# Transformer block: pooling and gated recurrence mixer, conv-gated feed-forward, two layer norms

A Trainium2 kernel in Tile, and a series of changes to it. Each change is traced through the code, then its result is given.

The kernel projects x by column tiles into PSUM units of tag "u", with every fp32 operand split into a high and a low float32r part and three matmuls per product. Four recurrent heads, four pooling groups and four gates are generators in `sides`; `pump` issues their steps between projection matmuls according to a model clock, and flags in `done` hold a step back until the tiles it shares are free. The mixed result is split into `bh` and `bl`, projected by `w_out`, added to the scaled x and normalized. A gated feed-forward with a three-tap convolution follows, with `down` adding row blocks into the `z` tiles and normalizing them into `out`. Dependencies between engines follow the order in which the code issues accesses to a tile.

## The inputs

The reference program's inputs, by name, type and shape:

~~~text
x: float32 [1, 1024, 1024]
w_in: float32 [1, 1024, 2560]
pool_w: float32 [1, 4, 128, 128]
pool_scale: float32 [1, 512]
hgrn_lb: float32 [2, 512]
hgrn_gnorm: float32 [1, 128]
w_out: float32 [1, 1024, 1024]
ln1_g: float32 [1, 1024]
ln1_b: float32 [1, 1024]
w_up: float32 [1, 1024, 5632]
conv_w: float32 [1, 3, 5632]
conv_b: float32 [1, 5632]
w_down: float32 [1, 2816, 1024]
ln2_g: float32 [1, 1024]
ln2_b: float32 [1, 1024]
~~~

## The kernel

This version passes the check below.

~~~python
from contextlib import ExitStack
import numpy as np
import concourse.bass as bass
import concourse.tile as tile
from concourse import mybir
from concourse._compat import with_exitstack
F32 = mybir.dt.float32
F32R = mybir.dt.float32r
U8 = mybir.dt.uint8
BF16 = mybir.dt.bfloat16
AF = mybir.ActivationFunctionType
ALU = mybir.AluOpType
AX = mybir.AxisListType
P = 128
T = 1024
D = 1024
KT = D // P
NH = 4
CW = 512
NC = T // P
NL = 7
DFF = 2816
NF = DFF // P
GRP = (2,) * 9 + (4,)
ALPHA = 2.0 ** 0.25
LN_EPS = 1e-5
RMS_EPS = 1e-6
PK_LB, PK_PS, PK_CW, PK_CB, PK_IC = 0, 8, 12, 12 + 6 * NF, 12 + 8 * NF
PK_GN = PK_IC + 64
PK_N = PK_GN + 1
SCRATCH = 1024
SPLIT = 5
SPREAD = (1, 3, 5, 6)
WARM = 16
GAPS = (6, 0.8, 5, 2.5, 4.0, 2.5, 9)
@with_exitstack
def block_kernel(ctx: ExitStack, tc: tile.TileContext, x, xT, w_ct, w_i, pool_w, w_out, w_up, w_down, pk, rows, masks, ident, out):
    nc = tc.nc
    V, A, G, PE = nc.vector, nc.scalar, nc.gpsimd, nc.tensor
    const = ctx.enter_context(tc.tile_pool(name="const", bufs=1))
    lnp = ctx.enter_context(tc.tile_pool(name="lnp", bufs=1))
    small = ctx.enter_context(tc.tile_pool(name="small", bufs=4))
    rawp = ctx.enter_context(tc.tile_pool(name="rawp", bufs=3))
    big = ctx.enter_context(tc.tile_pool(name="big", bufs=1))
    wp = ctx.enter_context(tc.tile_pool(name="wp", bufs=5))
    ps = ctx.enter_context(tc.tile_pool(name="ps", bufs=4, space=bass.MemoryType.PSUM))
    def unit():
        return ps.tile([P, 1024], F32, tag="u", name="u")
    def raw(src, pieces=1):
        r = rawp.tile([P, 1024], F32, tag="raw", name="raw")
        c = 1024 // pieces
        for i in range(pieces):
            nc.sync.dma_start(out=r[:, i * c:(i + 1) * c], in_=src[:, i * c:(i + 1) * c])
        return r
    def split(r, h, l):
        A.activation(out=h, in_=r, func=AF.Copy)
        V.tensor_tensor(out=l, in0=r, in1=h.bitcast(F32), op=ALU.subtract)
    def wpair():
        return wp.tile([P, 1024], F32R, tag="wh", name="wh"), wp.tile([P, 1024], F32R, tag="wl", name="wl")
    def weight(src, pieces=1):
        r = raw(src, pieces)
        h, l = wpair()
        c = 1024 // pieces
        for i in range(pieces):
            s = slice(i * c, (i + 1) * c)
            split(r[:, s], h[:, s], l[:, s])
        return h, l
    halves, whole = [slice(0, 512), slice(512, 1024)], slice(0, 1024)
    def mm3(o, ah, al, bh, bl, start, stop):
        PE.matmul(o, lhsT=ah, rhs=bh, start=start, stop=False)
        PE.matmul(o, lhsT=ah, rhs=bl, start=False, stop=False)
        PE.matmul(o, lhsT=al, rhs=bh, start=False, stop=stop)
    clock = [0.0]
    sides = []
    def tick(us):
        clock[0] += us
    def side(gen):
        sides.append([clock[0], gen])
    def pump(drain=False):
        while True:
            due = [s for s in sides if drain or s[0] <= clock[0]]
            if not due:
                return
            s = min(due, key=lambda e: e[0])
            try:
                s[0] = max(s[0], clock[0]) + next(s[1])
            except StopIteration:
                sides.remove(s)
    pkt = const.tile([P, PK_N], F32, name="pkt")
    identt = const.tile([P, P], F32, name="identt")
    onest = const.tile([P, P], F32R, name="onest")
    maskt = const.tile([P, NL, 512], U8, name="maskt")
    lbt = const.tile([P, 2, NH], F32, name="lbt")
    epst = const.tile([P, 2], F32, name="epst")
    bh = big.tile([P, KT, T], F32R, name="bh")
    bl = big.tile([P, KT, T], F32R, name="bl")
    hgp = tc.tile_pool(name="hgp", bufs=1)
    hg = hgp.__enter__()
    sets = [[hg.tile([P, 1024], F32, name=f"hg{i}_{j}") for j in range(5)] for i in range(2)]
    kmt = [lnp.tile([P, 1024], F32, tag=n, name=f"km{n}") for n in "gb"]
    yo = [hg.tile([P, 1024], F32, name=f"yo{j}") for j in range(NH)]
    vt = [hg.tile([P, 2, CW], F32, name=f"vt{j}") for j in range(4)]
    def proj_c(u, w, k, n):
        ns = slice(n * 512, (n + 1) * 512)
        ks = slice(k * P, (k + 1) * P)
        mm3(u[:, ns], w[0][:, ks], w[1][:, ks], bh[:, k, ns], bl[:, k, ns], k == 0, k == KT - 1)
    def proj_tile(w, k_outer=False):
        u = unit()
        kn = [(k, n) for k in range(KT) for n in range(2)] if k_outer else [(k, n) for n in range(2) for k in range(KT)]
        for k, n in kn:
            proj_c(u, w, k, n)
            tick(0.65)
            pump()
        return u
    def proj_i(ws):
        for tp in range(4):
            u = unit()
            for hf in range(2):
                ts = slice((2 * tp + hf) * P, (2 * tp + hf + 1) * P)
                o = u[:, hf * 512:(hf + 1) * 512]
                for k in range(KT):
                    ks = slice((k % 2) * 512, (k % 2 + 1) * 512)
                    wh, wl = ws[k // 2]
                    mm3(o, bh[:, k, ts], bl[:, k, ts], wh[:, ks], wl[:, ks], k == 0, k == KT - 1)
                    tick(0.65)
                    pump()
            A.activation(out=vt[tp], in_=u.rearrange("p (a b) -> p a b", a=2), func=AF.Copy)
            done.add(("v", tp))
    done = set()
    def col(c):
        return c // 2 * P + c % 2 * 512
    def vchunk(c, hs):
        j = c // 2 + c % 2 * 4
        return vt[j // 2][:, j % 2, hs]
    def view(t, off, *dims):
        return bass.AP(tensor=t.tensor, offset=off, ap=[[1024, P], *dims])
    def natural(ap, e):
        v = ap.rearrange("p (q e t) -> p q e t", e=2, t=P)[:, :, e, :]
        return v[:, :, ::-1] if e else v
    def stored(ap, e):
        return ap[:, e * 512:(e + 1) * 512].rearrange("p (q t) -> p q t", t=P)
    sumh, suml = (hg.tile([P, 1024], F32R, name=n) for n in ("sumh", "suml"))
    def sums_split(v):
        while "sum" in done:
            yield 0.5
        done.add("sum")
        split(v, sumh, suml)
    def sums():
        done.remove("sum")
        u = unit()
        for n in range(2):
            PE.matmul(u[:, halves[n]], lhsT=onest, rhs=sumh[:, halves[n]], start=True, stop=False)
            PE.matmul(u[:, halves[n]], lhsT=onest, rhs=suml[:, halves[n]], start=False, stop=True)
        tick(0.9)
        return u
    def hgrn_head(h, uf, uq):
        while h >= 2 and ("o", h - 2) not in done:
            yield 0.5
        F, K, Q, QF, sc = sets[h % 2]
        A.activation(out=F, in_=uf, func=AF.Sigmoid)
        V.tensor_scalar(out=F, in0=F, scalar1=lbt[:, 1, h:h + 1], scalar2=lbt[:, 0, h:h + 1], op0=ALU.mult, op1=ALU.add)
        V.tensor_scalar(out=K, in0=F, scalar1=-1.0, scalar2=1.0, op0=ALU.mult, op1=ALU.add)
        A.activation(out=Q, in_=uq, func=AF.Sigmoid)
        V.tensor_tensor(out=Q, in0=uq, in1=Q, op=ALU.mult)
        V.tensor_tensor(out=QF, in0=Q, in1=F, op=ALU.mult)
        V.tensor_tensor(out=Q, in0=Q, in1=K, op=ALU.mult)
        G.memset(sc, 0.0)
        yield GAPS[0] if h else GAPS[6]
        for lv in range(NL):
            hh = 1 << lv
            nb = 256 // hh
            def first(t, run=1, n=None):
                return view(t, 0, [512 + hh, 2], [2 * hh, nb], [run, n or hh])
            def second(t, run=1, n=None):
                return view(t, hh, [512 - hh, 2], [2 * hh, nb], [run, n or hh])
            km = kmt[h % 2][:, halves[lv % 2]]
            A.activation(out=km.rearrange("p (b o t) -> p o b t", o=2, t=hh), in_=first(K), func=AF.Copy)
            yield GAPS[1]
            ul = unit()
            for p in range(4):
                PE.matmul(ul[:, p * P:(p + 1) * P], lhsT=km[:, p * P:(p + 1) * P],
                          rhs=view(QF, p * P + hh, [2 * hh, 64 // hh], [512 - hh, 2], [1, hh]), start=True, stop=True)
            tick(0.9)
            if lv == 0:
                yield from sums_split(Q)
            if lv == 2:
                ud = sums()
                V.copy_predicated(out=sc.rearrange("p (o c) -> p o c", o=2),
                                  mask=maskt[:, 0:1, :].broadcast_to([P, 2, 512]),
                                  data=ud.rearrange("p (o c) -> p o c", o=2))
            V.tensor_tensor(out=first(K), in0=first(K), in1=second(F, 0), op=ALU.mult)
            V.tensor_tensor(out=second(QF), in0=second(QF), in1=first(F, 0), op=ALU.mult)
            o_t = "p (b o t) -> p o b t"
            V.copy_predicated(out=second(sc), mask=maskt[:, lv, :].rearrange(o_t, o=2, t=hh), data=ul[:, :512].rearrange(o_t, o=2, t=hh))
            V.tensor_tensor(out=view(F, 0, [512, 2], [2 * hh, nb]), in0=first(F, 1, 1).squeeze(3), in1=second(F, 1, 1).squeeze(3), op=ALU.mult)
            yield GAPS[2]
        while ("v", 3) not in done:
            yield 1.0
        hs = slice(h * P, (h + 1) * P)
        ut = unit()
        for c in range(NC - 1):
            PE.transpose(out=ut[:, c * P:(c + 1) * P], in_=K[:, col(c):col(c) + P], identity=identt)
        tick(1.0)
        KTr = Q
        A.activation(out=KTr[:, :7 * P], in_=ut[:, :7 * P], func=AF.Copy)
        yield GAPS[3]
        up = unit()
        for c in range(NC - 1):
            PE.matmul(up[:, c * P:(c + 1) * P], lhsT=KTr[:, c * P:(c + 1) * P], rhs=vchunk(c, hs), start=True, stop=True)
        tick(1.5)
        S = K
        V.tensor_copy(out=S[:, 0:P], in_=up[:, 0:P])
        for c in range(1, NC - 1):
            cs = slice(c * P, (c + 1) * P)
            V.scalar_tensor_tensor(out=S[:, cs], in0=S[:, (c - 1) * P:c * P], scalar=F[:, col(c):col(c) + 1], in1=up[:, cs], op0=ALU.mult, op1=ALU.add)
        yield GAPS[4]
        uo = unit()
        for c in range(NC):
            cs = slice(col(c), col(c) + P)
            PE.matmul(uo[:, cs], lhsT=vchunk(c, hs), rhs=sc[:, cs], start=True, stop=c == 0)
            if c:
                PE.matmul(uo[:, cs], lhsT=S[:, (c - 1) * P:c * P], rhs=QF[:, cs], start=False, stop=True)
        tick(3.3)
        sq = F
        A.activation(out=sq, in_=uo, func=AF.Square)
        yield from sums_split(sq)
        yield GAPS[5]
        us = sums()
        rs = Q
        A.activation(out=rs, in_=us, func=AF.Sqrt, scale=1.0 / P, bias=epst[:, 1:2])
        for i in range(4):
            c = slice(i * 256, (i + 1) * 256)
            V.reciprocal(out=rs[:, c], in_=rs[:, c])
            yield 2.0
        V.scalar_tensor_tensor(out=yo[h], in0=uo, scalar=pkt[:, PK_GN:PK_GN + 1], in1=rs, op0=ALU.mult, op1=ALU.mult)
        done.add(("o", h))
    def gate(h, u, sg):
        while h == 2 and ("p", 0) not in done:
            yield 0.5
        A.activation(out=sg, in_=u, func=AF.Sigmoid)
        V.tensor_tensor(out=sg, in0=u, in1=sg, op=ALU.mult)
        while ("o", h) not in done:
            yield 0.5
        V.tensor_tensor(out=yo[h], in0=yo[h], in1=sg, op=ALU.mult)
        done.add(("g", h))
    def pool_group(g, u, bufs, y, need):
        b0, b1, b2 = bufs
        while need not in done or (("p", g + 1) if g < 3 else ("g", 0)) not in done:
            yield 0.5
        for e in range(2):
            A.activation(out=natural(b0, e), in_=stored(u, e), func=AF.Copy)
        cur = b0
        yield 1.0
        for i in range(g + 1):
            w = 1 << i
            nxt = b1 if i % 2 == 0 else b2
            V.tensor_tensor(out=nxt[:, w:], in0=cur[:, w:], in1=cur[:, :T - w], op=ALU.add)
            G.tensor_copy(out=nxt[:, :w], in_=cur[:, :w])
            cur = nxt
            yield 1.3
        w = 2 << g
        G.tensor_tensor(out=cur[:, :16], in0=cur[:, :16], in1=pkt[:, PK_IC + 16 * g:PK_IC + 16 * (g + 1)], op=ALU.mult)
        G.tensor_tensor(out=cur[:, :16], in0=cur[:, :16], in1=b0[:, :16], op=ALU.subtract)
        V.scalar_tensor_tensor(out=cur[:, 16:], in0=cur[:, 16:], scalar=1.0 / w, in1=b0[:, 16:], op0=ALU.mult, op1=ALU.subtract)
        yield 1.3
        dh, dl = wpair()
        split(cur, dh, dl)
        yield 3.0
        gs = slice(g * P, (g + 1) * P)
        u2 = unit()
        for n in range(2):
            ns = slice(n * 512, (n + 1) * 512)
            mm3(u2[:, ns], pwh[:, gs], pwl[:, gs], dh[:, ns], dl[:, ns], True, True)
        tick(1.3)
        A.activation(out=y, in_=u2, func=AF.Identity, scale=pkt[:, PK_PS + g:PK_PS + g + 1])
        done.add(("p", g))
    warm = const.tile([P, 256], BF16, name="warm")
    V.memset(warm, 0.0)
    uw = unit()
    for i in range(WARM):
        PE.matmul(uw[:, :256], lhsT=warm[:, :P], rhs=warm, start=True, stop=True)
    stage = sets[0] + sets[1][2:]
    first, rest = slice(0, P), slice(P, 1024)
    ws = [wpair() for j in range(3)]
    def load(src, r, h, l, c, q=nc.sync):
        q.dma_start(out=r[:, c], in_=src[:, c])
        split(r[:, c], h[:, c], l[:, c])
    def load_w(j, c, q=nc.sync):
        load(w_ct[j], stage[j], *ws[j], c, q)
    def load_x(k, c):
        load(xT[k], stage[3 + k % 5], bh[:, k, :], bl[:, k, :], c)
    load_w(0, first, nc.scalar)
    load_x(0, halves[0])
    load_x(0, halves[1])
    load_w(1, first)
    load_w(2, first)
    load_w(0, rest)
    load_x(1, whole)
    load_w(1, rest)
    load_w(2, rest)
    us = [unit() for j in range(3)]
    for k in range(KT):
        if k >= 2:
            load_x(k, whole)
        if k == KT - 2:
            nc.sync.dma_start(out=pkt, in_=pk)
        if k == KT - 1:
            wq1 = weight(w_ct[3])
        for u, w in zip(us, ws):
            for n in range(2):
                proj_c(u, w, k, n)
    u0, u1, u2 = us
    mraw = sets[1][0][:, :NL * P]
    nc.sync.dma_start(out=mraw, in_=masks)
    nc.sync.dma_start(out=identt, in_=ident)
    for lv in range(NL):
        G.tensor_copy(out=maskt[:, lv, :].rearrange("p (c t) -> p c t", t=P),
                      in_=mraw[:, lv * P:(lv + 1) * P].rearrange("p (o t) -> p o t", o=1).broadcast_to([P, 4, P]))
    ones = sets[1][1][:, :P]
    G.memset(ones, 1.0)
    A.activation(out=onest, in_=ones, func=AF.Copy)
    V.memset(epst[:, 0:1], -0.5)
    V.memset(epst[:, 1:2], RMS_EPS)
    l3 = pkt[:, PK_LB:PK_LB + 8].rearrange("p (r h) -> p r h", r=2)
    mx = small.tile([P, NH], F32, tag="mx", name="mx")
    ex = small.tile([P, 2, NH], F32, tag="ex", name="ex")
    V.tensor_tensor(out=mx, in0=l3[:, 0, :], in1=l3[:, 1, :], op=ALU.max)
    for r in range(2):
        V.tensor_tensor(out=ex[:, r, :], in0=l3[:, r, :], in1=mx, op=ALU.subtract)
    A.activation(out=ex, in_=ex, func=AF.Exp)
    V.tensor_tensor(out=mx, in0=ex[:, 0, :], in1=ex[:, 1, :], op=ALU.add)
    V.reciprocal(out=mx, in_=mx)
    V.tensor_tensor(out=lbt[:, 0, :], in0=ex[:, 0, :], in1=mx, op=ALU.mult)
    V.tensor_scalar(out=lbt[:, 1, :], in0=lbt[:, 0, :], scalar1=-1.0, scalar2=1.0, op0=ALU.mult, op1=ALU.add)
    side(hgrn_head(0, u0, u1))
    wi = [weight(w_i[j]) for j in range(4)]
    pump()
    uq1 = proj_tile(wq1)
    uf1 = u2
    side(hgrn_head(1, uf1, uq1))
    proj_i(wi)
    pwh, pwl = (hg.tile([P, 512], F32R, name=n) for n in ("pwh", "pwl"))
    rp = rawp.tile([P, 1024], F32, tag="raw", name="rawpw")
    nc.sync.dma_start(out=rp[:, :512], in_=pool_w)
    split(rp[:, :512], pwh, pwl)
    ya = [sets[0][3], sets[0][4], sets[1][3], sets[1][4]]
    tmp = [hg.tile([P, 1024], F32, name=f"tmp{j}") for j in range(2)]
    pb = [tmp[0], sets[0][1], sets[0][2]]
    need = [("o", 2), ("o", 2), ("o", 3), ("o", 3)]
    uf = None
    ahead = [weight(w_ct[4])]
    for j in range(4, 16):
        while len(ahead) < 3 and j + len(ahead) < 16:
            ahead.append(weight(w_ct[j + len(ahead)]))
        w = ahead.pop(0)
        u = proj_tile(w, k_outer=j == 15)
        if j < 8:
            if j % 2 == 0:
                uf = u
            else:
                side(hgrn_head(j // 2, uf, u))
        elif 10 <= j < 14:
            side(pool_group(13 - j, u, pb, ya[j - 10], need[j - 10]))
        else:
            h = j - 8 if j < 10 else j - 12
            side(gate(h, u, tmp[h % 2]))
    pump(drain=True)
    for i, g in enumerate((3, 2, 1, 0)):
        split(ya[i], bh[:, g, :], bl[:, g, :])
    for h in range(NH):
        for e in range(2):
            split(stored(yo[h], e), natural(bh[:, 4 + h, :], e), natural(bl[:, 4 + h, :], e))
    hgp.__exit__(None, None, None)
    zp = ctx.enter_context(tc.tile_pool(name="zp", bufs=1, reuse_waits="tile"))
    z = [zp.tile([P, D], F32, name=f"z{t}") for t in range(NC)]
    def row(i, tag):
        r = lnp.tile([P, D], F32, tag=tag, name=f"row{i}")
        nc.sync.dma_start(out=r, in_=rows[i:i + 1, :].broadcast_to([P, D]))
        return r
    def rstd(mv):
        rs = small.tile([P, 1], F32, tag="rs", name="rs")
        G.tensor_scalar(out=rs, in0=mv[:, 1:2], scalar1=LN_EPS, scalar2=None, op0=ALU.add)
        G.tensor_tensor(out=rs, in0=rs, in1=epst[:, 0:1], op=ALU.pow)
        return rs
    late_shift = []
    def layer_norm(zt, gam, bet, st6, how, sink=None, last=False):
        mv = small.tile([P, 2], F32, tag="mv", name="mv")
        V.bn_aggr(out=mv, in_=st6.rearrange("p a b -> p (a b)"))
        rs = rstd(mv)
        while late_shift:
            late_shift.pop()()
        if how == "spread":
            V.scalar_tensor_tensor(out=zt, in0=zt, scalar=mv[:, 0:1], in1=gam, op0=ALU.subtract, op1=ALU.mult)
            A.activation(out=zt, in_=zt, func=AF.Identity, scale=rs)
            def shift(c):
                G.tensor_tensor(out=zt[:, c], in0=zt[:, c], in1=bet[:, c], op=ALU.add)
                nc.sync.dma_start(out=sink[:, c], in_=zt[:, c])
            if last:
                shift(halves[0])
                late_shift.append(lambda: shift(halves[1]))
            else:
                shift(whole)
            return
        parts = halves if how == "halves" else [slice(0, D)]
        for c in parts:
            V.scalar_tensor_tensor(out=zt[:, c], in0=zt[:, c], scalar=mv[:, 0:1], in1=gam[:, c], op0=ALU.subtract, op1=ALU.mult)
        for c in parts:
            V.scalar_tensor_tensor(out=zt[:, c], in0=zt[:, c], scalar=rs, in1=bet[:, c], op0=ALU.mult, op1=ALU.add)
            if sink is not None:
                nc.sync.dma_start(out=sink[:, c], in_=zt[:, c])
    def stats(zt, c, st6):
        V.bn_stats(out=st6[:, c.start // 512, :], in_=zt[:, c])
    w_rows = [None] * KT
    wop = tc.tile_pool(name="wop", bufs=1, side="right", reuse_waits="tile")
    wo_pool = wop.__enter__()
    def out_weight(k):
        if k < 5:
            return weight(w_out[k])
        r = raw(w_out[k])
        h, l = (wo_pool.tile([P, 1024], F32R, name=f"wo{n}{k}") for n in "hl")
        split(r, h, l)
        return h, l
    def out_proj(us, tl):
        for k in range(KT):
            if w_rows[k] is None:
                w_rows[k] = out_weight(k)
            wh, wl = w_rows[k]
            for u, t in zip(us, tl):
                ts = slice(t * P, (t + 1) * P)
                for n in range(2):
                    ns = slice(n * 512, (n + 1) * 512)
                    mm3(u[:, ns], bh[:, k, ts], bl[:, k, ts], wh[:, ns], wl[:, ns], k == 0, k == KT - 1)
    g1, b1_ = row(0, "g"), row(1, "b")
    def hidden(t):
        ut = unit()
        for k in range(KT):
            PE.transpose(out=ut[:, k * P:(k + 1) * P], in_=z[t][:, k * P:(k + 1) * P], identity=identt)
        ut3 = ut.rearrange("p (k t) -> p k t", t=P)
        ts = slice(t * P, (t + 1) * P)
        A.activation(out=bh[:, :, ts], in_=ut3, func=AF.Copy)
        V.tensor_tensor(out=bl[:, :, ts], in0=ut3, in1=bh[:, :, ts].bitcast(F32), op=ALU.subtract)
    late = []
    for tl in ((0, 1, 2), (3,), (4,), (5,), (6,), (7,)):
        us = [unit() for t in tl]
        out_proj(us, tl)
        for t in late:
            hidden(t)
        late = tl
        for u, t in zip(us, tl):
            xr = raw(x[t])
            V.scalar_tensor_tensor(out=z[t], in0=xr, scalar=ALPHA, in1=u, op0=ALU.mult, op1=ALU.add)
            st6 = small.tile([P, 2, 6], F32, tag="st6", name="st6")
            for c in halves:
                stats(z[t], c, st6)
            layer_norm(z[t], g1, b1_, st6, "whole")
    wop.__exit__(None, None, None)
    cvp = ctx.enter_context(tc.tile_pool(name="cvp", bufs=2, side="right", reuse_waits="tile"))
    gp = ctx.enter_context(tc.tile_pool(name="gp", bufs=5, side="right", reuse_waits="tile"))
    g2, b2 = row(2, "g"), row(3, "b")
    def up_mm(u, w, n):
        ns = slice(n * 512, (n + 1) * 512)
        for k in range(KT):
            ks = slice(k * P, (k + 1) * P)
            mm3(u[:, ns], w[0][:, ks], w[1][:, ks], bh[:, k, ns], bl[:, k, ns], k == 0, k == KT - 1)
    def conv(c, u, ft, part):
        cw = PK_CW + 3 * ft
        A.activation(out=c[:, part], in_=u[:, part], func=AF.Identity, scale=pkt[:, cw + 2:cw + 3], bias=pkt[:, PK_CB + ft:PK_CB + ft + 1])
        for j in (1, 0):
            o = slice(max(part.start, 2 - j), part.stop)
            i = slice(o.start - 2 + j, o.stop - 2 + j)
            V.scalar_tensor_tensor(out=c[:, o], in0=u[:, i], scalar=pkt[:, cw + j:cw + j + 1], in1=c[:, o], op0=ALU.mult, op1=ALU.add)
    def up_pair(f):
        wa, wv = weight(w_up[f]), weight(w_up[NF + f])
        ua, uv = unit(), unit()
        if f == 0:
            up_mm(ua, wa, 0)
            up_mm(uv, wv, 0)
            hidden(NC - 1)
            up_mm(ua, wa, 1)
            up_mm(uv, wv, 1)
        else:
            for u, w in ((ua, wa), (uv, wv)):
                for n in range(2):
                    up_mm(u, w, n)
        a, v = cvp.tile([P, T], F32, tag="ca", name="ca"), cvp.tile([P, T], F32, tag="cv", name="cv")
        gh, gl = gp.tile([P, T], F32R, tag="gh", name="gh"), gp.tile([P, T], F32R, tag="gl", name="gl")
        parts = halves if f == NF - 1 else [whole]
        for c in parts:
            conv(a, ua, f, c)
            A.activation(out=a[:, c], in_=a[:, c], func=AF.Gelu_apprx_tanh)
        for c in parts:
            conv(v, uv, NF + f, c)
            V.tensor_tensor(out=a[:, c], in0=a[:, c], in1=v[:, c], op=ALU.mult)
            split(a[:, c], gh[:, c], gl[:, c])
        return gh, gl
    def down(gi, fs, gs):
        ws = [weight(w_down[f]) for f in fs]
        for t in range(NC):
            ts = slice(t * P, (t + 1) * P)
            last = gi == len(GRP) - 1
            st6 = small.tile([P, 2, 6], F32, tag="st6", name="st6") if last else None
            us = [unit(), unit()] if last and t >= SPLIT else [unit()] * 2
            def drain(u, c):
                V.tensor_tensor(out=z[t][:, c], in0=u[:, c], in1=z[t][:, c], op=ALU.add)
                stats(z[t], c, st6)
            for u, c in zip(us, halves):
                for i, (gh, gl) in enumerate(gs):
                    mm3(u[:, c], gh[:, ts], gl[:, ts], ws[i][0][:, c], ws[i][1][:, c], i == 0, i == len(gs) - 1)
                if last and t >= SPLIT:
                    drain(u, c)
            if not last:
                if gi == 0:
                    V.scalar_tensor_tensor(out=z[t], in0=z[t], scalar=ALPHA, in1=u, op0=ALU.mult, op1=ALU.add)
                else:
                    V.tensor_tensor(out=z[t], in0=u, in1=z[t], op=ALU.add)
                continue
            if t < SPLIT:
                for c in halves:
                    drain(u, c)
            layer_norm(z[t], g2, b2, st6, "spread" if t in SPREAD else "whole" if t < NC - 1 else "halves", out[t * P:(t + 1) * P, :], t == NC - 2)
    f0 = 0
    pend = None
    for gi, n in enumerate(GRP):
        gs = []
        for i in range(n):
            gs.append(up_pair(f0 + i))
            if i == 0 and pend is not None:
                down(*pend)
        pend = (gi, list(range(f0, f0 + n)), gs)
        f0 += n
    down(*pend)
def _consts():
    s = np.arange(P)
    t = np.arange(P)
    masks = np.concatenate([s[:, None] // (1 << lv) == t[None, :] // (1 << lv) for lv in range(NL)], axis=1).astype(np.float32)
    ic = np.zeros((4, 16), np.float32)
    for g in range(4):
        ic[g] = 1.0 / np.minimum(np.arange(1, 17), 2 << g)
    return np.ascontiguousarray(masks), np.eye(P, dtype=np.float32), np.tile(ic.reshape(1, 64), (P, 1)).astype(np.float32)
def kernel(**inputs):
    import concourse.bacc as _bacc
    import concourse.tile as _tile
    from concourse import mybir as _mybir
    from concourse.bass_utils import run_bass_kernel_spmd as _run
    a = {k: np.asarray(v) for k, v in inputs.items()}
    x = a["x"][0]
    w_in = a["w_in"][0]
    def tiles(w):
        n = w.shape[1] // P
        return w.reshape(KT, P, n, P).transpose(2, 1, 0, 3).reshape(n, P, KT * P)
    wt = tiles(w_in)
    q0, f0 = 4, 8
    order = [f0, q0, f0 + 1, q0 + 1, f0 + 2, q0 + 2, f0 + 3, q0 + 3, 16, 17, 3, 2, 1, 0, 18, 19]
    w_i = w_in[:, 1536:1536 + CW].reshape(4, 2, P, CW).transpose(0, 2, 1, 3).reshape(4, P, 1024)
    chunks = np.arange(T).reshape(NC, P)
    order_t = np.concatenate([chunks[0::2].ravel(), chunks[1::2, ::-1].ravel()])
    masks, ident, ic = _consts()
    lb = a["hgrn_lb"].reshape(2, NH, P).transpose(2, 0, 1).reshape(P, 8)
    psc = a["pool_scale"][0].reshape(4, P).T
    cw = a["conv_w"][0].reshape(3, 2 * NF, P).transpose(2, 1, 0).reshape(P, 6 * NF)
    cb = a["conv_b"][0].reshape(2 * NF, P).T
    ins = {
        "x": x.reshape(NC, P, D),
        "xT": x.T[:, order_t].reshape(KT, P, T),
        "w_ct": wt[order],
        "w_i": w_i,
        "pool_w": a["pool_w"][0].transpose(1, 0, 2).reshape(P, 512),
        "w_out": a["w_out"][0].reshape(KT, P, D),
        "w_up": tiles(a["w_up"][0]),
        "w_down": a["w_down"][0].reshape(NF, P, D),
        "pk": np.concatenate([lb, psc, cw, cb, ic, a["hgrn_gnorm"][0].reshape(P, 1)], axis=1),
        "rows": np.concatenate([a["ln1_g"], a["ln1_b"], a["ln2_g"], a["ln2_b"]], axis=0),
        "masks": masks,
        "ident": ident,
    }
    nc = _bacc.Bacc("TRN2", target_bir_lowering=False, num_devices=1, dynamic_dma_scratch_size=SCRATCH)
    arrays, args = {}, []
    for name, v in ins.items():
        v = np.ascontiguousarray(v)
        arrays[f"in_{name}"] = v
        args.append(nc.dram_tensor(f"in_{name}", v.shape, _mybir.dt.from_np(v.dtype), kind="ExternalInput").ap())
    args.append(nc.dram_tensor("out_0", (T, D), F32, kind="ExternalOutput").ap())
    with _tile.TileContext(nc) as tc:
        block_kernel(tc, *args)
    r = _run(nc, [arrays], core_ids=[0])
    return r.results[0]["out_0"].reshape(1, T, D)
~~~

## The check

Each version is built for the chip and then run in the instruction-level simulator with its race detector on. The run must end, and the outputs must be finite and agree with the reference within bounds. A version can fail by a data race (a PSUM bank conflict among them), a semaphore race, a deadlock, NaN or inf, wrong values, a read of memory that it has not written, or a refusal by the build. The simulator fills memory that was never written with NaN and refuses most reads of bytes that still belong to an earlier tile. Tile gives a tile its slot at its first write; tiles of one tag take their slots in the order in which the code first writes them, while other ready work may be reordered; a deadlock over slots is found when the kernel is built.

## Change 1, to the kernel above

~~~diff
--- before.py
+++ after.py
@@ -30,8 +30,8 @@
 PK_N = PK_GN + 1
 SCRATCH = 1024
 SPLIT = 5
-SPREAD = (1, 3, 5, 6)
-WARM = 16
+SPREAD = (1,3,5)
+WARM = 8
 GAPS = (6, 0.8, 5, 2.5, 4.0, 2.5, 9)
 @with_exitstack
 def block_kernel(ctx: ExitStack, tc: tile.TileContext, x, xT, w_ct, w_i, pool_w, w_out, w_up, w_down, pk, rows, masks, ident, out):
@@ -139,23 +139,19 @@
         return v[:, :, ::-1] if e else v
     def stored(ap, e):
         return ap[:, e * 512:(e + 1) * 512].rearrange("p (q t) -> p q t", t=P)
-    sumh, suml = (hg.tile([P, 1024], F32R, name=n) for n in ("sumh", "suml"))
     def sums_split(v):
-        while "sum" in done:
-            yield 0.5
-        done.add("sum")
-        split(v, sumh, suml)
-    def sums():
-        done.remove("sum")
+        h, l = wpair()
+        split(v, h, l)
+        return h, l
+    def sums(hl):
+        h, l = hl
         u = unit()
         for n in range(2):
-            PE.matmul(u[:, halves[n]], lhsT=onest, rhs=sumh[:, halves[n]], start=True, stop=False)
-            PE.matmul(u[:, halves[n]], lhsT=onest, rhs=suml[:, halves[n]], start=False, stop=True)
+            PE.matmul(u[:, halves[n]], lhsT=onest, rhs=h[:, halves[n]], start=True, stop=False)
+            PE.matmul(u[:, halves[n]], lhsT=onest, rhs=l[:, halves[n]], start=False, stop=True)
         tick(0.9)
         return u
     def hgrn_head(h, uf, uq):
-        while h >= 2 and ("o", h - 2) not in done:
-            yield 0.5
         F, K, Q, QF, sc = sets[h % 2]
         A.activation(out=F, in_=uf, func=AF.Sigmoid)
         V.tensor_scalar(out=F, in0=F, scalar1=lbt[:, 1, h:h + 1], scalar2=lbt[:, 0, h:h + 1], op0=ALU.mult, op1=ALU.add)
@@ -182,9 +178,9 @@
                           rhs=view(QF, p * P + hh, [2 * hh, 64 // hh], [512 - hh, 2], [1, hh]), start=True, stop=True)
             tick(0.9)
             if lv == 0:
-                yield from sums_split(Q)
+                diag = sums_split(Q)
             if lv == 2:
-                ud = sums()
+                ud = sums(diag)
                 V.copy_predicated(out=sc.rearrange("p (o c) -> p o c", o=2),
                                   mask=maskt[:, 0:1, :].broadcast_to([P, 2, 512]),
                                   data=ud.rearrange("p (o c) -> p o c", o=2))
@@ -223,9 +219,9 @@
         tick(3.3)
         sq = F
         A.activation(out=sq, in_=uo, func=AF.Square)
-        yield from sums_split(sq)
+        sp = sums_split(sq)
         yield GAPS[5]
-        us = sums()
+        us = sums(sp)
         rs = Q
         A.activation(out=rs, in_=us, func=AF.Sqrt, scale=1.0 / P, bias=epst[:, 1:2])
         for i in range(4):
@@ -233,20 +229,8 @@
             V.reciprocal(out=rs[:, c], in_=rs[:, c])
             yield 2.0
         V.scalar_tensor_tensor(out=yo[h], in0=uo, scalar=pkt[:, PK_GN:PK_GN + 1], in1=rs, op0=ALU.mult, op1=ALU.mult)
-        done.add(("o", h))
-    def gate(h, u, sg):
-        while h == 2 and ("p", 0) not in done:
-            yield 0.5
-        A.activation(out=sg, in_=u, func=AF.Sigmoid)
-        V.tensor_tensor(out=sg, in0=u, in1=sg, op=ALU.mult)
-        while ("o", h) not in done:
-            yield 0.5
-        V.tensor_tensor(out=yo[h], in0=yo[h], in1=sg, op=ALU.mult)
-        done.add(("g", h))
-    def pool_group(g, u, bufs, y, need):
+    def pool_group(g, u, bufs, y):
         b0, b1, b2 = bufs
-        while need not in done or (("p", g + 1) if g < 3 else ("g", 0)) not in done:
-            yield 0.5
         for e in range(2):
             A.activation(out=natural(b0, e), in_=stored(u, e), func=AF.Copy)
         cur = b0
@@ -273,12 +257,11 @@
             mm3(u2[:, ns], pwh[:, gs], pwl[:, gs], dh[:, ns], dl[:, ns], True, True)
         tick(1.3)
         A.activation(out=y, in_=u2, func=AF.Identity, scale=pkt[:, PK_PS + g:PK_PS + g + 1])
-        done.add(("p", g))
-    warm = const.tile([P, 256], BF16, name="warm")
+    warm = const.tile([P, 512], BF16, name="warm")
     V.memset(warm, 0.0)
     uw = unit()
     for i in range(WARM):
-        PE.matmul(uw[:, :256], lhsT=warm[:, :P], rhs=warm, start=True, stop=True)
+        PE.matmul(uw[:, :512], lhsT=warm[:, :P], rhs=warm, start=True, stop=True)
     stage = sets[0] + sets[1][2:]
     first, rest = slice(0, P), slice(P, 1024)
     ws = [wpair() for j in range(3)]
@@ -344,9 +327,7 @@
     nc.sync.dma_start(out=rp[:, :512], in_=pool_w)
     split(rp[:, :512], pwh, pwl)
     ya = [sets[0][3], sets[0][4], sets[1][3], sets[1][4]]
-    tmp = [hg.tile([P, 1024], F32, name=f"tmp{j}") for j in range(2)]
-    pb = [tmp[0], sets[0][1], sets[0][2]]
-    need = [("o", 2), ("o", 2), ("o", 3), ("o", 3)]
+    pb = [hg.tile([P, 1024], F32, name=f"pb{j}") for j in range(3)]
     uf = None
     ahead = [weight(w_ct[4])]
     for j in range(4, 16):
@@ -359,11 +340,14 @@
                 uf = u
             else:
                 side(hgrn_head(j // 2, uf, u))
-        elif 10 <= j < 14:
-            side(pool_group(13 - j, u, pb, ya[j - 10], need[j - 10]))
+        elif j < 12:
+            side(pool_group(11 - j, u, pb, ya[j - 8]))
         else:
-            h = j - 8 if j < 10 else j - 12
-            side(gate(h, u, tmp[h % 2]))
+            h = j - 12
+            sg = pb[h % 3]
+            A.activation(out=sg, in_=u, func=AF.Sigmoid)
+            V.tensor_tensor(out=sg, in0=u, in1=sg, op=ALU.mult)
+            V.tensor_tensor(out=yo[h], in0=yo[h], in1=sg, op=ALU.mult)
     pump(drain=True)
     for i, g in enumerate((3, 2, 1, 0)):
         split(ya[i], bh[:, g, :], bl[:, g, :])
@@ -550,7 +534,7 @@
         return w.reshape(KT, P, n, P).transpose(2, 1, 0, 3).reshape(n, P, KT * P)
     wt = tiles(w_in)
     q0, f0 = 4, 8
-    order = [f0, q0, f0 + 1, q0 + 1, f0 + 2, q0 + 2, f0 + 3, q0 + 3, 16, 17, 3, 2, 1, 0, 18, 19]
+    order = [f0, q0, f0 + 1, q0 + 1, f0 + 2, q0 + 2, f0 + 3, q0 + 3, 3, 2, 1, 0, 16, 17, 18, 19]
     w_i = w_in[:, 1536:1536 + CW].reshape(4, 2, P, CW).transpose(0, 2, 1, 3).reshape(4, P, 1024)
     chunks = np.arange(T).reshape(NC, P)
     order_t = np.concatenate([chunks[0::2].ravel(), chunks[1::2, ::-1].ravel()])
~~~

The change drops hgrn_head's set wait and the done-flag waits of pool_group and the gate, runs the gates inline after reordered pool tiles, moves the sums operands into wpair tiles, and resizes the warm-up. Two things are to be checked: whether each pool_group writes its ya tile only after heads 2 and 3 last use that set's QF or sc, and whether the five wh/wl slots serve the added pairs without a cycle.

`ya[0]` is `sets[0][3]`, which head 2 holds as QF, and `A.activation(out=y, in_=u2, ...)` of `pool_group(3)` writes it. Head 2 reads QF last at `rhs=QF[:, cs]`, under `uo`. Only `clock` now places one before the other, and dependencies follow the order of issue.

Head 2 joins `sides` after j = 5, at clock 100.6. Its yields before `uo` are 6, seven times 0.8 + 5, then 2.5 and 4.0: 53.1, and rounding up to pumps brings that line near 162. `pool_group(3)` joins after j = 8, at 138.1, and yields 1.0 + 4 × 1.3 + 1.3 + 3.0 = 10.5; its `y` write is issued near 153. Head 2's 4.0 is still ahead, so its state matmuls read pool output as QF.

In `proj_i` the four `wi` pairs and head 0's `diag` fill five slots, so head 1's split waits for head 0's `sums(diag)`. That reads nothing of the waiting pair and other ready work may pass, so no circle forms. The kernel ends with `yo[2]` wrong.

Verdict: it gives wrong values.

Result: the version gave wrong values.

~~~text
output 0 (1, 1024, 1024): relative error 3.559e-01 (under 2e-2 is asked for); farthest at (0, 554, 474): -3.19071888923645 for 2.7999260425567627
~~~

## Change 2, to the kernel above

~~~diff
--- before.py
+++ after.py
@@ -497,27 +497,23 @@
         ws = [weight(w_down[f]) for f in fs]
         for t in range(NC):
             ts = slice(t * P, (t + 1) * P)
+            u = unit()
+            for n in range(2):
+                ns = slice(n * 512, (n + 1) * 512)
+                for i, (gh, gl) in enumerate(gs):
+                    mm3(u[:, ns], gh[:, ts], gl[:, ts], ws[i][0][:, ns], ws[i][1][:, ns], i == 0, i == len(gs) - 1)
             last = gi == len(GRP) - 1
-            st6 = small.tile([P, 2, 6], F32, tag="st6", name="st6") if last else None
-            us = [unit(), unit()] if last and t >= SPLIT else [unit()] * 2
-            def drain(u, c):
-                V.tensor_tensor(out=z[t][:, c], in0=u[:, c], in1=z[t][:, c], op=ALU.add)
-                stats(z[t], c, st6)
-            for u, c in zip(us, halves):
-                for i, (gh, gl) in enumerate(gs):
-                    mm3(u[:, c], gh[:, ts], gl[:, ts], ws[i][0][:, c], ws[i][1][:, c], i == 0, i == len(gs) - 1)
-                if last and t >= SPLIT:
-                    drain(u, c)
             if not last:
                 if gi == 0:
                     V.scalar_tensor_tensor(out=z[t], in0=z[t], scalar=ALPHA, in1=u, op0=ALU.mult, op1=ALU.add)
                 else:
                     V.tensor_tensor(out=z[t], in0=u, in1=z[t], op=ALU.add)
                 continue
-            if t < SPLIT:
-                for c in halves:
-                    drain(u, c)
-            layer_norm(z[t], g2, b2, st6, "spread" if t in SPREAD else "whole" if t < NC - 1 else "halves", out[t * P:(t + 1) * P, :], t == NC - 2)
+            st6 = small.tile([P, 2, 6], F32, tag="st6", name="st6")
+            for c in halves:
+                V.tensor_tensor(out=z[t][:, c], in0=u[:, c], in1=z[t][:, c], op=ALU.add)
+                stats(z[t], c, st6)
+            layer_norm(z[t], g2, b2, st6, "whole" if t < NC - 1 else "halves", out[t * P:(t + 1) * P, :])
     f0 = 0
     pend = None
     for gi, n in enumerate(GRP):
@@ -550,7 +546,7 @@
         return w.reshape(KT, P, n, P).transpose(2, 1, 0, 3).reshape(n, P, KT * P)
     wt = tiles(w_in)
     q0, f0 = 4, 8
-    order = [f0, q0, f0 + 1, q0 + 1, f0 + 2, q0 + 2, f0 + 3, q0 + 3, 16, 17, 3, 2, 1, 0, 18, 19]
+    order = [f0, q0, f0 + 1, q0 + 1, f0 + 2, q0 + 2, f0 + 3, q0 + 3, 3, 2, 1, 0, 16, 17, 18, 19]
     w_i = w_in[:, 1536:1536 + CW].reshape(4, 2, P, CW).transpose(0, 2, 1, 3).reshape(4, P, 1024)
     chunks = np.arange(T).reshape(NC, P)
     order_t = np.concatenate([chunks[0::2].ravel(), chunks[1::2, ::-1].ravel()])
~~~

The change gives down one unit per row block with a single drain loop, stops using the spread layer norm, and reorders the w_ct column tiles in order. Two things are to be checked: whether the tile that order places at each j is the one the loop's branch for that j expects, and whether layer_norm stores every row block of out in full with late_shift unused.

`w_ct` is `wt[order]`, so `proj_tile` at j projects column tile `order[j]`. The loop's branches are untouched: j = 8 and 9 take the `else` with `h = j - 8`, `10 <= j < 14` calls `pool_group(13 - j, ...)`, and j = 14 and 15 take `h = j - 12`. In the kernel above these receive 16 and 17, then 3, 2, 1, 0, then 18 and 19.

Now `order[8:14]` is 3, 2, 1, 0, 16, 17. Gates 0 and 1 get pool tiles 3 and 2, pool groups 3 and 2 get tiles 1 and 0, and groups 1 and 0 get gate tiles 16 and 17. All shapes agree, so nothing stops the build, but `yo[0]`, `yo[1]` and all four `ya` are computed from the wrong columns: six of the eight k blocks of `bh`.

In `layer_norm` "whole" has the one part `slice(0, D)` and "halves" has two of 512, each followed by its `dma_start` into `sink[:, c]`. Only the "spread" branch appends to `late_shift`, so all 1024 columns of each block are stored. What they store rests on wrong mixer values.

Verdict: it gives wrong values.

Result: the version gave wrong values.

~~~text
output 0 (1, 1024, 1024): relative error 1.268e+00 (under 2e-2 is asked for); farthest at (0, 484, 315): 6.159584999084473 for -11.658102035522461
~~~

## Change 3, to the kernel above

This one passes the check and is taken as given; a later change starts from it.

~~~diff
--- before.py
+++ after.py
@@ -31,7 +31,7 @@
 SCRATCH = 1024
 SPLIT = 5
 SPREAD = (1, 3, 5, 6)
-WARM = 16
+WARM = 8
 GAPS = (6, 0.8, 5, 2.5, 4.0, 2.5, 9)
 @with_exitstack
 def block_kernel(ctx: ExitStack, tc: tile.TileContext, x, xT, w_ct, w_i, pool_w, w_out, w_up, w_down, pk, rows, masks, ident, out):
~~~

## Change 4, on top of change 3

~~~diff
--- before.py
+++ after.py
@@ -30,7 +30,7 @@
 PK_N = PK_GN + 1
 SCRATCH = 1024
 SPLIT = 5
-SPREAD = (1, 3, 5, 6)
+SPREAD = (0,1,2,3,4,5,6)
 WARM = 8
 GAPS = (6, 0.8, 5, 2.5, 4.0, 2.5, 9)
 @with_exitstack
~~~

The change extends SPREAD to row blocks 0 through 6, so every block but the last normalizes through the Vector, Scalar and GpSimd path of layer_norm. Two things are to be checked: whether the four small slots of mv and rs are released in an order that lets consecutive spread blocks proceed, and whether the shift held in late_shift for block 6 runs on its own zt and sink before the kernel ends.

Each `layer_norm` call allocates one `mv` and one `rs`, tags of `small` with `bufs=4`. On the spread path `mv` is written by `V.bn_aggr` and read by the `G.tensor_scalar` of `rstd` and by `V.scalar_tensor_tensor`; `rs` is written on G and read by `A.activation(out=zt, ..., scale=rs)`. All of these are issued inside the call. The fifth block's `mv` and `rs` thus wait only on readers that stand four calls earlier in the code, and none of those readers needs anything from the later block. Seven spread blocks in a row proceed through the four slots.

`shift` uses `zt`, `bet` and `sink`, not `mv` or `rs`, so a held shift keeps no small slot. For t = 6, `t == NC - 2` makes `last` true: columns 0 to 511 are shifted and stored at once, and the lambda for `halves[1]` goes into `late_shift`. It closes over that call's own parameters, so it keeps `z[6]` and its rows of `out`. Block 7 takes "halves", and `while late_shift:` in its call issues the rest before the kernel ends.

Verdict: it passes the check.

Result: the version passed the check.

## Change 5, on top of change 4

~~~diff
--- before.py
+++ after.py
@@ -30,7 +30,7 @@
 PK_N = PK_GN + 1
 SCRATCH = 1024
 SPLIT = 5
-SPREAD = (0,1,2,3,4,5,6)
+SPREAD = (1,3,5)
 WARM = 8
 GAPS = (6, 0.8, 5, 2.5, 4.0, 2.5, 9)
 @with_exitstack
~~~

The change cuts SPREAD to (1,3,5), so row blocks 0, 2, 4 and 6 take the "whole" path of layer_norm while 1, 3 and 5 keep "spread". Two things are to be checked: whether block 6, called with last true, stores all its columns to out without late_shift, and whether the mv and rs slots are ordered correctly as the two paths alternate.

With t = 6 outside `SPREAD` and 6 < `NC - 1`, the call passes "whole" together with `last` true. `last` is tested only under `if how == "spread":`. The path falls through to `parts = [slice(0, D)]`, and the second loop issues one `dma_start` of `sink[:, 0:1024]` after the `V.scalar_tensor_tensor` that adds `bet`. Blocks 1, 3 and 5 have `last` false and run `shift(whole)` inside their own calls, so `late_shift` stays empty and the `while` in block 7 has nothing to issue. Every block stores its 1024 columns.

In both paths `mv` is written by `V.bn_aggr` and read by G in `rstd` and by one or two Vector instructions. `rs` is written on G and read either by the Scalar `A.activation(..., scale=rs)` or by the Vector `scalar=rs`. Each reader is issued in the call that wrote the tile. A slot is released after all accessors, whichever engine they use, so for its slot the fifth call's first write waits only for accessors in earlier calls. Those need no later tile, and the alternation leaves the order intact.

Verdict: it passes the check.

Result: the version passed the check.
